# A change to a kernel

A Trainium2 kernel in Tile. Each change is traced through the code before it is run; then its result is given, and at the end why.

## The inputs

From the reference program:

~~~python
D_MODEL = 1024
BATCH = 1
SEQ = 1024
DEPTH = 1
DEC_BATCH = 8
DEC_SEQ = 1
PAST_LEN = 2048
PAGE_SIZE = 128
HEAD_DIM = 64
HEADS_PER_GROUP = 4
ATTN_GROUPS = ((128, 1), (512, 4), (2048, 16))
N_ATTN_GROUPS = len(ATTN_GROUPS)
ATTN_WIDTH = N_ATTN_GROUPS * HEADS_PER_GROUP * HEAD_DIM
ATTN_OUT_WIDTH = HEADS_PER_GROUP * HEAD_DIM
SSM_CH_PER_GROUP = 16
SSM_STATE = 64
SSM_WIDTH = D_MODEL // 2
SSM_GROUPS = SSM_WIDTH // SSM_CH_PER_GROUP
D_FF = 2816
DT_MIN = 0.01
DT_MAX = 0.1
RMS_EPS = 1e-6
Q_BLOCK = 128
COL_Q = SSM_WIDTH
COL_K = COL_Q + ATTN_WIDTH
COL_V = COL_K + ATTN_WIDTH
COL_GATE_SSM = COL_V + ATTN_WIDTH
COL_GATE_ATTN = COL_GATE_SSM + D_MODEL
IN_WIDTH = COL_GATE_ATTN + D_MODEL
kernel_name = "gated_s5_dilated_attn_macaron_step"
~~~

## The kernel

This version passes the check below. Parts that the changes do not touch are left out, as marked.

~~~python
import math
from contextlib import ExitStack
import numpy as np
import concourse.bass as bass
import concourse.tile as tile
from concourse import mybir
F32 = mybir.dt.float32
F32R = mybir.dt.float32r
I32 = mybir.dt.int32
AF = mybir.ActivationFunctionType
ALU = mybir.AluOpType
PSUM = bass.MemoryType.PSUM
D = 1024
KT = 8
NT = 1032
CH = 344
NCH = 3
DFF = 2816
NF = DFF // 128
EPS = 1e-6
NEG = -1e30
MAGIC = 12582912.0
WIN = (128, 512, 2048)
DIL = (1, 4, 16)
SB = 4
INS = ['x_prompt', 'x_sample', 'cache_kv_w128', 'cache_kv_w512', 'cache_kv_w2048', 'state_ssm_re', 'state_ssm_im',
       'g_ffn1', 'w1_gate', 'w1_up', 'w1_down', 'g_mix', 'w_in', 'g_q', 'g_k', 'ssm_a_re', 'ssm_a_im', 'ssm_log_dt',
       'ssm_b_re', 'ssm_b_im', 'ssm_c_re', 'ssm_c_im', 'ssm_d', 'w_glu', 'b_glu', 'w_ssm_proj', 'w_attn_proj', 'w_o',
       'g_ffn2', 'w2_gate', 'w2_up', 'w2_down']
OUTS = [(1, 1024, 1024), (8, 1, 1024), (1, 1, 128, 2, 4, 64), (1, 1, 512, 2, 4, 64), (1, 1, 1024, 2, 4, 64),
        (1, 1, 32, 64), (1, 1, 32, 64), (1, 8, 128, 2, 4, 64), (1, 8, 512, 2, 4, 64), (1, 8, 2048, 2, 4, 64),
        (1, 8, 32, 64), (1, 8, 32, 64)]
def st(a, d, n):
    return slice(a, a + d * (n - 1) + 1, d)
class Step:
    def __init__(s, tc, ins, outs):
        s.tc, s.nc, s.i, s.o = tc, tc.nc, ins, outs
        s.n = 0
    def consts(s):
        nc = s.nc
        ip = s.cst.tile([128, 128], I32, name="ip")
        nc.gpsimd.iota(ip, pattern=[[1, 128]], base=0, channel_multiplier=-1)
        s.ident = s.cst.tile([128, 128], F32, name="ident")
        nc.vector.tensor_scalar(s.ident, ip, 0.0, None, op0=ALU.is_equal)
        s.ones = s.cst.tile([128, 128], F32, name="ones")
        nc.vector.memset(s.ones, 1.0)
        s.bones = s.cst.tile([128, 128], F32, name="bones")
        nc.vector.memset(s.bones, 0.0)
        for h in range(2):
            nc.vector.memset(s.bones[64 * h:64 * h + 64, 64 * h:64 * h + 64], 1.0)
        s.eps = s.cst.tile([128, 1], F32, name="eps")
        nc.vector.memset(s.eps, EPS)
        s.gains = s.cst.tile([128, 3, KT], F32, name="gains")
        for z, nm in enumerate(('g_ffn1', 'g_mix', 'g_ffn2')):
            nc.scalar.dma_start(s.gains[:, z], s.i[nm].rearrange("o (k p) -> p (o k)", p=128))
        nc.vector.tensor_scalar(s.gains, s.gains, -0.5, None, op0=ALU.mult)
        s.gqk = s.cst.tile([128, 2, 3], F32, name="gqk")
        for z, nm in enumerate(('g_q', 'g_k')):
            for h in range(2):
                nc.scalar.dma_start(s.gqk[64 * h:64 * h + 64, z], s.i[nm].rearrange("o g d -> d (o g)"))
        nc.vector.tensor_scalar(s.gqk, s.gqk, -0.5, None, op0=ALU.mult)
        s.bglu = s.cst.tile([128, 4], F32, name="bglu")
        nc.scalar.dma_start(s.bglu, s.i['b_glu'].rearrange("o (m p) -> p (o m)", p=128))
        nc.vector.tensor_scalar(s.bglu, s.bglu, 0.5, None, op0=ALU.mult)
    def tables(s, name):
        s.tc.keep_in_program_order(s.nc.scalar.preload_act_table_set(name))
    def rsq(s, pool, p, scale, n=CH):
        nc = s.nc
        v = pool.tile([128, CH], F32, name="rv", bufs=2)
        nc.vector.tensor_scalar(v[:, :n], p, scale, EPS, op0=ALU.mult, op1=ALU.add)
        r0 = pool.tile([128, CH], F32, name="r0", bufs=2)
        nc.scalar.activation(r0[:, :n], p, AF.Ln, scale=scale, bias=s.eps)
        nc.scalar.activation(r0[:, :n], r0[:, :n], AF.Exp, scale=-0.5)
        nc.vector.tensor_mul(v[:, :n], v[:, :n], r0[:, :n])
        nc.vector.tensor_mul(v[:, :n], v[:, :n], r0[:, :n])
        nc.vector.scalar_tensor_tensor(v[:, :n], v[:, :n], 3.0, r0[:, :n], op0=ALU.subtract, op1=ALU.mult)
        return v
    def norm(s, pool, c, z, xT, ah, al):
        nc = s.nc
        s.tables("natural_log_exp_and_others")
        ss = pool.tile([128, CH], F32, name="ss", bufs=1)
        for k in range(KT):
            if k == 0:
                nc.scalar.activation(ss, xT[c][:, k], AF.Square)
            else:
                sq = pool.tile([128, CH], F32, name="sq", bufs=2)
                nc.scalar.activation(sq, xT[c][:, k], AF.Square)
                nc.vector.tensor_add(ss, ss, sq)
        p = s.pt.tile([128, 512], F32, name="pT")
        nc.tensor.matmul(p[:, :CH], s.ones, ss, start=True, stop=True)
        r = s.rsq(pool, p[:, :CH], 1.0 / D)
        for k in range(KT):
            xn = pool.tile([128, CH], F32, name="xn", bufs=2)
            nc.vector.scalar_tensor_tensor(xn, xT[c][:, k], s.gains[:, z, k:k + 1], r, op0=ALU.mult, op1=ALU.mult)
            nc.scalar.copy(ah[c][:, k], xn)
            nc.vector.tensor_sub(al[c][:, k], xn, ah[c][:, k])
    def loadw(s, src, k=KT):
        nc = s.nc
        raw = s.wp.tile([128, KT, 128], F32, name="raw", bufs=2)
        nc.sync.dma_start(raw[:, :k], src)
        s.shift()
        h = s.wp.tile([128, KT, 128], F32R, name="wh", bufs=4)
        l = s.wp.tile([128, KT, 128], F32R, name="wl", bufs=4)
        nc.scalar.copy(h[:, :k], raw[:, :k])
        nc.vector.tensor_sub(l[:, :k], raw[:, :k], h[:, :k])
        return h, l
    def colw(s, w, c0, k=KT):
        return s.loadw(w[0].rearrange("(k p) f -> p k f", p=128)[:, :, c0:c0 + 128], k)
    def mm3(s, p, W, A, kts, first=True, last=True):
        nc = s.nc
        h, l = W
        n = 3 * len(kts)
        i = 0
        for kw, ka in kts:
            for w, a in ((h, A[0]), (h, A[1]), (l, A[0])):
                nc.tensor.matmul(p, w[:, kw], a[:, ka], start=first and i == 0, stop=last and i == n - 1)
                i += 1
    def dense(s, W, c, kts=None, A=None):
        p = s.pm.tile([128, 512], F32, name="pm")
        s.mm3(p[:, :CH], W, A or (s.ah[c], s.al[c]), kts or [(k, k) for k in range(KT)])
        return p[:, :CH]
    def new_act(s):
        s.ah = [s.act.tile([128, KT, CH], F32R, name=f"ah{c}") for c in range(NCH)]
        s.al = [s.act.tile([128, KT, CH], F32R, name=f"al{c}") for c in range(NCH)]
    def ffn(s, hp, tmp, wg, wu, wd, xT, after, fill=None):
        nc = s.nc
        H = {}
        def gateup(f):
            Wg, Wu = s.colw(wg, 128 * f), s.colw(wu, 128 * f)
            hh = hp.tile([128, NCH, CH], F32R, name="hh")
            hl = hp.tile([128, NCH, CH], F32R, name="hl")
            for c in range(NCH):
                pg, pu = s.dense(Wg, c), s.dense(Wu, c)
                h = tmp.tile([128, CH], F32, name="h")
                nc.scalar.activation(h, pg, AF.Silu)
                nc.vector.tensor_mul(h, h, pu)
                nc.scalar.copy(hh[:, c], h)
                nc.vector.tensor_sub(hl[:, c], h, hh[:, c])
            H[f] = hh, hl
        def down(fs):
            W = [s.loadw(wd[0][128 * f:128 * f + 128, :].rearrange("p (m q) -> p m q", q=128)) for f in fs]
            last = fs[-1] == NF - 1
            if last:
                order = [(m, c) for c in range(NCH) for m in range(KT)]
            else:
                order = [(m, c) for m in range(KT) for c in range(NCH)]
            for m, c in order:
                p = s.pm.tile([128, 512], F32, name="pm")[:, :CH]
                for i, f in enumerate(fs):
                    s.mm3(p, W[i], H[f], [(m, c)], i == 0, i == len(fs) - 1)
                nc.vector.scalar_tensor_tensor(xT[c][:, m], p, 0.5, xT[c][:, m], op0=ALU.mult, op1=ALU.add)
                if last and m == KT - 1:
                    after(c)
        for f in range(0, NF, 2):
            gateup(f)
            gateup(f + 1)
            if f and f < NF - 2:
                down((f - 2, f - 1))
            if fill:
                fill(f // 2)
        down(range(NF - 4, NF))
    def pexp(s, out, x, t):
        V = s.nc.vector
        k, r, p, ki = t([128, 32]), t([128, 32]), t([128, 32]), t([128, 32], I32)
        V.tensor_scalar(x, x, -87.0, 88.0, op0=ALU.max, op1=ALU.min)
        V.tensor_scalar(k, x, 1 / math.log(2), MAGIC, op0=ALU.mult, op1=ALU.add)
        V.tensor_scalar(k, k, MAGIC, None, op0=ALU.subtract)
# ... lines 168 to 172 left out
        V.tensor_scalar(ki, k, 127.0, 8388608.0, op0=ALU.add, op1=ALU.mult)
        V.scalar_tensor_tensor(out, p, 1.0, ki.bitcast(F32), op0=ALU.add, op1=ALU.mult)
    def ssm_pools(s, pp, tp):
        def t(sh, dt=F32, pool=None):
            s.n += 1
            return (pool or tp).tile(sh, dt, name=f"st{s.n}")
        return t, lambda sh: t(sh, F32, pp)
    def poles(s, pool):
        s.PO = pool.tile([128, 41, 32], F32, name="PO", bufs=1)
        s.PW = s.PO[:, 0:18].rearrange("p (z k) g -> p z k g", z=2)
        s.ER, s.EI = s.PO[:, 18:28], s.PO[:, 28:38]
        s.rho, s.fr, s.fi = s.PO[:, 38], s.PO[:, 39], s.PO[:, 40]
    def ssm_poles(s, tp):
        nc, i = s.nc, s.i
        V = nc.vector
        t, _ = s.ssm_pools(tp, tp)
# ... lines 189 to 193 left out
        pa = s.pt.tile([128, 512], F32, name="pT")
# ... lines 195 to 207 left out
        V.tensor_scalar(k, k, MAGIC, None, op0=ALU.subtract)
        c1, c2 = 6.28125, float(np.float32(1.9350051879882812e-3))
# ... lines 210 to 214 left out
        nc.scalar.activation(cs, th, AF.Sin, scale=0.5)
        V.tensor_mul(cs, cs, cs)
        V.tensor_scalar(cs, cs, -2.0, 1.0, op0=ALU.mult, op1=ALU.add)
        PW = s.PW
# ... lines 219 to 223 left out
        def cmul(outr, outi, ar, ai, br, bi, n):
            V.tensor_mul(m1[:, :n], ar, br)
            V.tensor_mul(m2[:, :n], ai, bi)
            V.tensor_sub(outr, m1[:, :n], m2[:, :n])
            V.tensor_mul(m1[:, :n], ar, bi)
            V.tensor_mul(m2[:, :n], ai, br)
            V.tensor_add(outi, m1[:, :n], m2[:, :n])
# ... lines 231 to 234 left out
        ER, EI = s.ER, s.EI
# ... lines 236 to 269 left out
    def ssm_tables(s, tp, n):
        nc = s.nc
        P = nc.gpsimd
        if n == 0:
            s.ssm_poles(tp)
            return
        if n > 8:
            return
        for g0 in (4 * n - 4, 4 * n - 2):
            sl = slice(g0, g0 + 2)
            R = tp.tile([128, 2, 2, 128], F32, name="R", bufs=1)
            q1, q2 = tp.tile([128, 2, 64], F32, name="q1", bufs=1), tp.tile([128, 2, 64], F32, name="q2", bufs=1)
            CR, CI = R[:, :, 0], R[:, :, 1]
            P.tensor_copy(CR[:, :, 0], s.ER[:, 3, sl])
            P.tensor_copy(CI[:, :, 0], s.EI[:, 3, sl])
            L = 1
            while L < 128:
                sh = [128, 2, L]
                q = 3 + L.bit_length() - 1
                br, bi = s.ER[:, q, sl, None].to_broadcast(sh), s.EI[:, q, sl, None].to_broadcast(sh)
                P.tensor_mul(q1[:, :, :L], CR[:, :, :L], br)
                P.tensor_mul(q2[:, :, :L], CI[:, :, :L], bi)
                P.tensor_sub(CR[:, :, L:2 * L], q1[:, :, :L], q2[:, :, :L])
                P.tensor_mul(q1[:, :, :L], CR[:, :, :L], bi)
                P.tensor_mul(q2[:, :, :L], CI[:, :, :L], br)
                P.tensor_add(CI[:, :, L:2 * L], q1[:, :, :L], q2[:, :, :L])
                L *= 2
            nc.gpsimd.dma_start(s.r_d[:, sl], R)
    def ssm_setup(s, pp, tp):
        nc, i = s.nc, s.i
        V = nc.vector
# ... lines 301 to 326 left out
        for z, dst in ((0, s.C1), (1, s.C2)):
            pc = s.pt.tile([128, 512], F32, name="pT")
# ... lines 329 to 345 left out
        for z, dst in ((0, s.H), (1, HT)):
            pc = s.pt.tile([128, 512], F32, name="pT")
# ... lines 348 to 360 left out
    def ssm_batch(s, sp, bt):
        nc = s.nc
        V, P = nc.vector, nc.gpsimd
        g0 = 4 * bt
        sl = slice(g0, g0 + 4)
        def T(nm, sh, bufs=2):
            return sp.tile(sh, F32, name=nm, bufs=bufs)
        R = T("R", [128, 4, 2, 128])
        nc.sync.dma_start(R, s.r_d[:, sl])
        CR, CI = R[:, :, 0], R[:, :, 1]
        RH = T("RH", [128, 4, 128])
        P.tensor_copy(RH, s.rho[:, sl, None].to_broadcast([128, 4, 128]))
        P.memset(RH[:, :, 0:1], 0.0)
        def pw(z, n):
            return s.PW[:, z, 0:n, sl].rearrange("p k g -> p g k")[:, :, :, None].to_broadcast([128, 4, n, 16])
        def ch(x, n):
            return x[:, sl, None, :].to_broadcast([128, 4, n, 16])
        def mul(o, a, b):
            for g in range(4):
                V.tensor_mul(o[:, g], a[:, g], b[:, g])
        def flat(x, n):
            return x[:, :, :n].rearrange("p g k c -> p g (k c)")
        BP, CP = T("BP", [128, 4, 8, 16], 1), T("CP", [128, 4, 9, 16])
# ... lines 384 to 391 left out
        pb = s.pt.tile([128, 4, 128], F32, name="pT")
        for g in range(4):
            nc.tensor.transpose(pb[:, g], BP[:, g].rearrange("p k c -> p (k c)"), s.ident)
        BPT = T("BPT", [128, 4, 128])
        nc.scalar.copy(BPT, pb)
        p0 = s.pt.tile([16, 4, 128], F32, name="pT")
# ... lines 398 to 402 left out
        TT = T("TT", [128, 4, 128])
# ... lines 404 to 406 left out
        U = T("U", [128, 4, 144])
# ... lines 408 to 413 left out
        for h in range(2):
            hs = slice(2 * h, 2 * h + 2)
            gs = slice(g0 + 2 * h, g0 + 2 * h + 2)
            pv = s.pt.tile([128, 2, 144], F32, name="pT")
# ... lines 418 to 428 left out
        ZT = T("VT", [128, 4, 128], 1)
        nc.scalar.mul(ZT[0:64], z[64:128], -1.0)
        nc.scalar.copy(ZT[64:128], z[0:64])
        S = T("S", [128, 4, 137])
# ... lines 433 to 438 left out
        Y = T("Y", [128, 4, 136])
        for h in range(2):
            py = s.pt.tile([128, 2, 136], F32, name="pT")
# ... lines 442 to 448 left out
    def ssm_finish(s, sp):
        nc = s.nc
        p = s.pt.tile([128, 512], F32, name="pT")
        nc.tensor.transpose(p[:32, :128], s.fin, s.ident)
        f = sp.tile([32, 128], F32, name="finT", bufs=1)
        nc.vector.tensor_copy(f, p[:32, :128])
        nc.sync.dma_start(s.o[5][0, 0], f[:, 0:64])
        nc.sync.dma_start(s.o[6][0, 0], f[:, 64:128])
        p = s.pt.tile([128, 512], F32, name="pT")
        for q in range(2):
            nc.tensor.transpose(p[:, 128 * q:128 * q + 128], s.ns.rearrange("p b g -> p (b g)")[:, 128 * q:128 * q + 128], s.ident)
        f2 = sp.tile([128, 2, 128], F32, name="nsT", bufs=1)
        nc.vector.tensor_copy(f2, p[:, :256].rearrange("p (a b) -> p a b", a=2))
        for k in range(2):
            nc.sync.dma_start(s.o[10 + k][0].rearrange("b g p -> (b g) p").rearrange("(q r) p -> r q p", q=2),
                              f2[:, :, 64 * k:64 * k + 64])
    def att_setup(s, tp):
        nc = s.nc
        V = nc.vector
        ip, ev = tp.tile([128, 256], I32, name="aip"), tp.tile([128, 128], I32, name="aev")
        f = tp.tile([128, 256], F32, name="aif")
        s.m12, s.m3 = s.cst.tile([128, 256], F32, name="m12"), s.cst.tile([128, 128], F32, name="m3")
        nc.gpsimd.iota(ip, pattern=[[-1, 256]], base=128, channel_multiplier=1)
        V.tensor_copy(f, ip)
        V.tensor_scalar(s.m12, f, 0.0, NEG, op0=ALU.is_lt, op1=ALU.mult)
        V.tensor_scalar(f, f, 128.0, NEG, op0=ALU.is_gt, op1=ALU.mult)
# ... lines 475 to 477 left out
        V.tensor_scalar(s.m3, s.m3, NEG, None, op0=ALU.mult)
        V.tensor_add(s.m3, s.m3, s.m12[:, 128:256])
    def block(s, g, b):
        if g == 0:
            return slice(128 * b, 128 * b + 128)
        if g == 1:
            return st(b // 2 + 512 * (b % 2), 4, 128)
        return st(b, 8, 128)
    def keys(s, g, b):
        two = (b > 0) if g == 0 else (b % 2 == 1) if g == 1 else False
        if not two:
            return s.block(g, b), [b], s.m3 if g == 2 else s.m12[:, 128:]
        return (slice(128 * b - 128, 128 * b + 128) if g == 0 else st(b // 2, 4, 256)), [b - 1, b], s.m12
    def make_v(s, ap, hp, g, vT):
        nc = s.nc
        vx = ap.tile([128, 8, 192], F32, name="vx")
        nc.gpsimd.memset(vx[:, :, 64:128], 1.0)
        for hb in range(2):
            p = s.pt.tile([128, 4, 128], F32, name="pT")
            for b in range(4):
                nc.tensor.transpose(p[:, b], vT[:, s.block(g, 4 * hb + b)], s.ident)
            nc.scalar.copy(vx[:, 4 * hb:4 * hb + 4].rearrange("p b (x d) -> p b x d", d=64)[:, :, 0:3:2],
                           p.rearrange("p b (x d) -> p b x d", d=64))
        o = s.o[2 + g][0, 0]
        for b in range(8):
            src = vx[:, b].rearrange("p (x d) -> p x d", d=64)[:, 0:3:2]
            if g == 0:
                if b == 7:
                    nc.sync.dma_start(o[:, 1, 2 * hp:2 * hp + 2, :], src)
            elif g == 1:
                if b % 2:
                    nc.sync.dma_start(o[st(b // 2, 4, 128), 1, 2 * hp:2 * hp + 2, :], src)
            else:
                nc.sync.dma_start(o[st(b, 8, 128), 1, 2 * hp:2 * hp + 2, :], src)
        return vx
    def store_k(s, ap, hp, g, kT):
        nc = s.nc
        n = min(WIN[g], 1024) // 128
        o = s.o[2 + g][0, 0].rearrange("(b p) x h d -> p b x (h d)", p=128)
        for b0 in range(0, n, 4):
            nb = min(4, n - b0)
            p = s.pt.tile([128, 4, 128], F32, name="pT")
            for b in range(nb):
                t0 = 1024 - 128 * n + 128 * (b0 + b)
                nc.tensor.transpose(p[:, b], kT[:, t0:t0 + 128], s.ident)
            ko = ap.tile([128, 4, 128], F32, name="w", bufs=2)
            nc.vector.tensor_copy(ko[:, :nb], p[:, :nb])
            nc.sync.dma_start(o[:, b0:b0 + nb, 0, 128 * hp:128 * hp + 128], ko[:, :nb])
    def store_sample(s, ap, hp, g, qT, kT, vT):
        nc = s.nc
        sk = ap.tile([128, 3, 8], F32, name="sk")
        for z, x in enumerate((qT, kT, vT)):
            nc.vector.tensor_copy(sk[:, z], x[:, 1024:1032])
        p = s.pt.tile([128, 512], F32, name="pT")
        nc.tensor.transpose(p[:24, :128], sk.rearrange("p z b -> p (z b)"), s.ident)
        so = ap.tile([24, 128], F32, name="so")
        nc.vector.tensor_copy(so, p[:24, :128])
        c0 = 256 * g + 128 * hp
        nc.sync.dma_start(s.s_d.rearrange("z b f -> (z b) f")[:, c0:c0 + 128], so)
        for z in range(2):
            nc.sync.dma_start(s.o[7 + g][0, :, WIN[g] - 1, z, 2 * hp:2 * hp + 2, :],
                              so[8 * z + 8:8 * z + 16].rearrange("p (h d) -> p h d", d=64))
    def unit(s, ap, hp, g, qT, kT, vx):
        nc = s.nc
        V = nc.vector
        out = []
        for h in range(2):
            mx, nm = ap.tile([128, 8], F32, name="mx"), ap.tile([128, 8], F32, name="nm")
            num = ap.tile([128, 8, 128], F32, name="num", bufs=6)
            hs = slice(64 * h, 64 * h + 64)
            acc = None
            for b in range(8):
                ks, kb, mask = s.keys(g, b)
                nk = 128 * len(kb)
                p = s.pt.tile([128, 256], F32, name="pT")
                nc.tensor.matmul(p[:, :nk], qT[hs, s.block(g, b)], kT[hs, ks], start=True, stop=True)
                sm = ap.tile([128, 256], F32, name="sm", bufs=3)
                V.tensor_tensor_reduce(sm[:, :nk], p[:, :nk], mask, 0.125, -3.0e38, ALU.add, ALU.max, mx[:, b:b + 1])
                V.tensor_scalar(nm[:, b:b + 1], mx[:, b:b + 1], -1.0, None, op0=ALU.mult)
                nc.scalar.activation(sm[:, :nk], sm[:, :nk], AF.Exp, bias=nm[:, b:b + 1])
                pt = s.pt.tile([128, 2, 128], F32, name="pT")
                for i in range(len(kb)):
                    nc.tensor.transpose(pt[:, i], sm[:, 128 * i:128 * i + 128], s.ident)
                P = ap.tile([128, 2, 128], F32, name="P", bufs=3)
                (V.tensor_copy if b % 2 else nc.scalar.copy)(P[:, :len(kb)], pt[:, :len(kb)])
                if b % 4 == 0:
                    acc = s.pacc.tile([128, 4, 128], F32, name="acc")
                for i, k in enumerate(kb):
                    nc.tensor.matmul(acc[:, b % 4], vx[:, k, 64 * h:64 * h + 128], P[:, i], start=i == 0, stop=i == len(kb) - 1)
                if b % 4 == 3:
                    nc.scalar.copy(num[:, b - 3:b + 1], acc)
            pm = s.pt.tile([128, 512], F32, name="pT")
            nc.tensor.transpose(pm[:8, :128], mx, s.ident)
            mt = ap.tile([8, 128], F32, name="mt")
            V.tensor_copy(mt, pm[:8, :128])
            nc.sync.dma_start(s.m_d[hp * 2 + h, g], mt)
            out.append(num)
        return out
    def combine(s, ap, hp, nums):
        nc = s.nc
        V = nc.vector
        def view(t, g, hf):
            if g == 0:
                return t[:, 4 * hf:4 * hf + 4].rearrange("p b n -> p (b n)")
            if g == 1:
                return t.rearrange("p (r f) n -> p n r f", f=2)[:, :, :, hf]
            return t.rearrange("p j n -> p n j")[:, 64 * hf:64 * hf + 64]
        def nat(t, g):
            if g == 0:
                return t
            return t.rearrange("p (n r) -> p n r", r=4 * g)
        for h in range(2):
            for hf in range(2):
                mv = []
                for g in range(3):
                    m = ap.tile([128, 512], F32, name=f"mb{g}", bufs=1)
                    src = s.m_d[hp * 2 + h, g]
                    if g == 0:
                        sv = src[4 * hf:4 * hf + 4, :]
                    elif g == 1:
                        sv = src.rearrange("(r f) n -> f r n", f=2)[hf]
                    else:
                        sv = src[:, 64 * hf:64 * hf + 64]
                    a = sv.shape[0]
                    nc.sync.dma_start(m.rearrange("p (a n) -> p a n", a=a), sv[None].to_broadcast([128] + list(sv.shape)))
                    mv.append(m if g == 0 else m.rearrange("p (r n) -> p n r", r=a))
                mt = ap.tile([128, 512], F32, name="mtop", bufs=1)
                V.tensor_max(nat(mt, 1), nat(mv[0], 1), mv[1])
                V.tensor_max(nat(mt, 2), nat(mt, 2), mv[2])
                acc = ap.tile([128, 512], F32, name="cacc", bufs=1)
                for g in range(3):
                    w = ap.tile([128, 512], F32, name="w", bufs=2)
                    V.tensor_sub(nat(w, g), mv[g], nat(mt, g))
                    nc.scalar.activation(w, w, AF.Exp)
                    if g == 0:
                        V.tensor_mul(acc, w, view(nums[g][h], g, hf))
                    else:
                        V.tensor_mul(nat(w, g), nat(w, g), view(nums[g][h], g, hf))
                        V.tensor_add(acc, acc, w)
                r = ap.tile([128, 512], F32, name="mtop", bufs=1)
                a, b = (slice(0, 64), slice(64, 128)) if h == 0 else (slice(64, 128), slice(0, 64))
                V.reciprocal(r[a], acc[b])
                V.tensor_mul(s.ao[a, hp, 512 * hf:512 * hf + 512], r[a], acc[a])
    def sample_att(s, ap, hp):
        nc = s.nc
        V = nc.vector
        f0 = 128 * hp
        sc = ap.tile([128, 3, 16], F32, name="ssc", bufs=1)
        vs = []
        def big():
            return ap.tile([128, 8, 128], F32, name="num", bufs=6)
        for g in range(3):
# ... lines 630 to 633 left out
            V.tensor_mul(qb, qb, kt)
            V.tensor_reduce(sc[:, g], qb.rearrange("p b (h d) -> p (b h) d", d=64), op=ALU.add, axis=mybir.AxisListType.X)
        eq, ek = big(), big()
        for z, t in ((0, eq), (1, ek)):
            nc.sync.dma_start(t[:3], s.s_d[z].rearrange("b (g f) -> g b f", g=3)[:, :, f0:f0 + 128])
        V.tensor_mul(eq[:3], eq[:3], ek[:3])
        se = ap.tile([3, 16], F32, name="sse", bufs=1)
        V.tensor_reduce(se, eq[:3].rearrange("p b (h d) -> p (b h) d", d=64), op=ALU.add, axis=mybir.AxisListType.X)
        for g in range(3):
            vt = big()
            cv = s.i['cache_kv_w%d' % WIN[g]][0].rearrange("b (r e) x h d -> e r b x (h d)", e=DIL[g])[0]
            nc.sync.dma_start(vt, cv[:, :, 1, f0:f0 + 128])
            vs.append(vt)
        ev = big()
        nc.sync.dma_start(ev[:3], s.s_d[2].rearrange("b (g f) -> g b f", g=3)[:, :, f0:f0 + 128])
        ps = s.pt.tile([128, 512], F32, name="pT")
        for g in range(3):
            nc.tensor.transpose(ps[:16, 128 * g:128 * g + 128], sc[:, g], s.ident)
        nc.tensor.transpose(ps[:16, 384:387], se, s.ident[:3, :3])
        mx, dn = ap.tile([16, 1], F32, name="smx", bufs=1), ap.tile([16, 1], F32, name="sdn", bufs=1)
        V.tensor_reduce(mx, ps[:16, :387], op=ALU.max, axis=mybir.AxisListType.X)
        V.tensor_scalar(mx, mx, -0.125, None, op0=ALU.mult)
        P = ap.tile([16, 387], F32, name="sP", bufs=1)
        nc.scalar.activation(P, ps[:16, :387], AF.Exp, scale=0.125, bias=mx)
        V.tensor_reduce(dn, P, op=ALU.add, axis=mybir.AxisListType.X)
        V.reciprocal(dn, dn)
        V.tensor_scalar(P, P, dn, None, op0=ALU.mult)
        pt = s.pt.tile([128, 4, 16], F32, name="pT")
        for g in range(3):
            nc.tensor.transpose(pt[:, g], P[:, 128 * g:128 * g + 128], s.ident[:16, :16])
        nc.tensor.transpose(pt[:3, 3], P[:, 384:387], s.ident[:16, :16])
        PT = ap.tile([128, 4, 16], F32, name="sPT", bufs=1)
        V.tensor_copy(PT[:, 0:3], pt[:, 0:3])
        V.tensor_copy(PT[:3, 3], pt[:3, 3])
        po = s.pt.tile([128, 8, 2], F32, name="pT")
        for b in range(8):
            for g in range(3):
                nc.tensor.matmul(po[:, b], vs[g][:, b], PT[:, g, 2 * b:2 * b + 2], start=g == 0, stop=False)
            nc.tensor.matmul(po[:, b], ev[:3, b], PT[:3, 3, 2 * b:2 * b + 2], start=False, stop=True)
        for h in range(2):
            nc.vector.tensor_copy(s.ao[64 * h:64 * h + 64, hp, 1024:1032], po[64 * h:64 * h + 64, :, h])
    def run(s):
        tc, nc, i = s.tc, s.nc, s.i
        with ExitStack() as ctx:
            def pool(c, name, bufs=1, **kw):
                return c.enter_context(tc.tile_pool(name=name, bufs=bufs, reuse_waits="tile", **kw))
# ... lines 680 to 683 left out
            s.g_d = tc.dram_tile([16, 128, NCH, CH], F32, name="g_d")
            s.m_d = tc.dram_tile([4, 3, 8, 128], F32, name="m_d")
            s.p_d = tc.dram_tile([128, 41, 32], F32, name="p_d")
            s.r_d = tc.dram_tile([128, 32, 2, 128], F32, name="r_d")
            s.s_d = tc.dram_tile([3, 8, 768], F32, name="s_d")
            s.x_d = tc.dram_tile([NCH, 128, KT, CH], F32, name="x_d")
            s.cst = pool(ctx, "cst")
            s.wp = pool(ctx, "wp")
            s.act = pool(ctx, "act")
            def psum(c, a, b, n=0, acc=0):
                s.pm, s.pt = pool(c, "pm", a, space=PSUM), pool(c, "pt", b, space=PSUM)
                if n:
                    s.pn = pool(c, "pn", n, space=PSUM)
                    s.pacc = pool(c, "pacc", acc, space=PSUM)
            s.consts()
            copies = []
            for g in (2, 1, 0):
                for b in range(8):
                    n = WIN[g] - 1
                    for r0 in range(0, n, 256):
                        r1 = min(n, r0 + 256)
                        copies.append((s.o[7 + g][0, b, r0:r1].rearrange("r x h d -> r (x h d)"),
                                       i['cache_kv_w%d' % WIN[g]][0, b, r0 + 1:r1 + 1].rearrange("r x h d -> r (x h d)")))
            def shift():
                if copies:
                    tc.keep_in_program_order(nc.scalar.dma_start(*copies.pop(0)))
            s.shift = shift
            with ExitStack() as c1:
                psum(c1, 6, 2)
                xp, tmp = pool(c1, "xp"), pool(c1, "tmp", 2)
                xT = [xp.tile([128, KT, CH], F32, name=f"xT{c}") for c in range(NCH)]
                with ExitStack() as c_:
# ... lines 716 to 719 left out
                for c in range(NCH):
                    s.norm(tmp, c, 0, xT, s.ah, s.al)
                def after(c):
                    if c == 0:
                        s.new_act()
                    s.norm(tmp, c, 1, xT, s.ah, s.al)
                    nc.sync.dma_start(s.x_d[c], xT[c])
                s.ffn(hp, tmp, i['w1_gate'], i['w1_up'], i['w1_down'], xT, after, lambda n: s.ssm_tables(stp, n))
            with ExitStack() as c2:
                psum(c2, 3, 3, 1, 1)
                s.mix(c2)
            with ExitStack() as c4:
                psum(c4, 6, 2)
                xp = pool(c4, "xp2")
                xT = [xp.tile([128, KT, CH], F32, name=f"xT{c}") for c in range(NCH)]
                for c in range(NCH):
                    nc.sync.dma_start(xT[c], s.x_d[c])
                tmp = pool(c4, "tmp2", 2)
                mh, ml = s.ah, s.al
                s.new_act()
                for c in range(NCH):
                    for m in range(KT):
                        W = s.colw(i['w_o'], 128 * m)
                        p = s.dense(W, c, A=(mh[c], ml[c]))
                        nc.vector.scalar_tensor_tensor(xT[c][:, m], p, 0.5, xT[c][:, m], op0=ALU.mult, op1=ALU.add)
                    s.norm(tmp, c, 2, xT, s.ah, s.al)
                hpc = ExitStack()
                hp = pool(hpc, "hp2", 4)
                s.ffn(hp, tmp, i['w2_gate'], i['w2_up'], i['w2_down'], xT, lambda c: s.store_x(tmp, xT, c))
                while copies:
                    shift()
                hpc.close()
    def load_x(s, tmp, xT):
        nc = s.nc
        for b in range(9):
            n = 128 if b < 8 else 8
            xr = tmp.tile([128, D], F32, name="xr", bufs=2)
            nc.sync.dma_start(xr[:n], s.i['x_prompt'][0, 128 * b:128 * b + 128, :] if b < 8 else s.i['x_sample'][:, 0, :])
            for hf in range(2):
                p = s.pt.tile([128, 4, 128], F32, name="pT")
                for k in range(4):
                    nc.tensor.transpose(p[:, k, :n], xr[:n, (hf * 4 + k) * 128:(hf * 4 + k + 1) * 128], s.ident[:n, :n])
                c0 = 128 * b
                while c0 < 128 * b + n:
                    c = c0 // CH
                    c1 = min((c + 1) * CH, 128 * b + n)
                    (nc.vector.tensor_copy if hf else nc.scalar.copy)(
                        xT[c][:, 4 * hf:4 * hf + 4, c0 - c * CH:c1 - c * CH], p[:, :, c0 - 128 * b:c1 - 128 * b])
                    c0 = c1
    def store_x(s, tmp, xT, c):
        nc = s.nc
        y = s.o[0][0]
        if True:
            for t0 in range(0, CH, 128):
                n = min(128, CH - t0)
                xr = tmp.tile([128, D], F32, name="xr", bufs=1)
                for hf in range(2):
                    p = s.pt.tile([128, 4, 128], F32, name="pT")
                    for k in range(4):
                        nc.tensor.transpose(p[:n, k], xT[c][:, 4 * hf + k, t0:t0 + n], s.ident)
                    (nc.vector.tensor_copy if hf else nc.scalar.copy)(
                        xr[:n, 512 * hf:512 * hf + 512].rearrange("p (k q) -> p k q", q=128), p[:n])
                g0 = c * CH + t0
# ... lines 783 to 786 left out
    def gate(s, gp, m):
        nc = s.nc
        W = s.colw(s.i['w_in'], 2816 + 128 * m)
        for c in range(NCH):
            p = s.dense(W, c)
            g = gp.tile([128, CH], F32, name="gt", bufs=2)
            nc.scalar.activation(g, p, AF.Tanh, scale=0.5)
            nc.sync.dma_start(s.g_d[m][:, c], g)
    def qk_tile(s, ap, tmp, z, hp, g):
        nc = s.nc
        W = s.colw(s.i['w_in'], 512 + 768 * z + 256 * g + 128 * hp)
        t = ap.tile([128, NT], F32, name="qT" if z == 0 else "kT")
        for c in range(NCH):
            p = s.dense(W, c)
            tc_ = t[:, CH * c:CH * c + CH]
            nc.scalar.copy(tc_, p)
            sq = tmp.tile([128, CH], F32, name="hsq", bufs=1)
            nc.scalar.activation(sq, tc_, AF.Square)
            p2 = s.pn.tile([128, 512], F32, name="pn")
            nc.tensor.matmul(p2[:, :CH], s.bones, sq, start=True, stop=True)
            r = s.rsq(tmp, p2[:, :CH], 1.0 / 64)
            nc.vector.scalar_tensor_tensor(tc_, tc_, s.gqk[:, z, g:g + 1], r, op0=ALU.mult, op1=ALU.mult)
        return t
    def v_tile(s, ap, hp, g):
        W = s.colw(s.i['w_in'], 512 + 1536 + 256 * g + 128 * hp)
        t = ap.tile([128, NT], F32, name="vT", bufs=1)
        for c in range(NCH):
            s.nc.scalar.copy(t[:, CH * c:CH * c + CH], s.dense(W, c))
        return t
    def mix(s, ctx):
        tc, nc, i = s.tc, s.nc, s.i
        def pool(c, name, bufs=1, **kw):
            return c.enter_context(tc.tile_pool(name=name, bufs=bufs, reuse_waits="tile", **kw))
        with ExitStack() as c2:
            aop = pool(c2, "aop")
            s.ao = aop.tile([128, 2, NT], F32, name="ao")
            with ExitStack() as c_:
                s.att_setup(pool(c_, "atmp"))
            gp = pool(c2, "gp")
            with ExitStack() as c:
                up, kp = pool(c, "up", 2), pool(c, "kp")
                for m in range(4):
                    W = s.colw(i['w_in'], 128 * m)
                    ut, us = up.tile([128, 8, 128], F32, name="ut"), up.tile([128, 8], F32, name="us")
                    for ch in range(NCH):
                        p = s.dense(W, ch)
                        nn = 43 if ch < 2 else 42
                        nc.scalar.copy(ut[:, :, 43 * ch:43 * ch + nn].rearrange("p j n -> p n j"),
                                       p[:, :8 * nn].rearrange("p (n j) -> p n j", j=8))
                        if ch == 2:
                            nc.scalar.copy(us, p[:, 336:344])
                    for g in range(8):
                        dst = s.u_d[8 * m + g, 7, 0]
                        nc.sync.dma_start(bass.AP(tensor=dst.tensor, offset=dst.offset, ap=[[128, 16], [-2048, 8], [1, 128]]),
                                          ut[16 * g:16 * g + 16])
                    nc.sync.dma_start(s.us_d[128 * m:128 * m + 128], us)
                with ExitStack() as c_:
                    s.ssm_setup(kp, pool(c_, "ktmp"))
                s.tables("gelu_apprx_tanh_and_others")
                sp = pool(c, "sp", 2)
                for bt in range(8):
                    s.ssm_batch(sp, bt)
                    s.gate(gp, bt)
                s.ssm_finish(sp)
            s.tables("natural_log_exp_and_others")
            with ExitStack() as c:
                qp, ap, tmp = pool(c, "qp", 2), pool(c, "ap", 2), pool(c, "tmpq", 2)
                for hp in range(2):
                    nums = []
                    for g in range(3):
                        qT, kT, vT = s.qk_tile(qp, tmp, 0, hp, g), s.qk_tile(qp, tmp, 1, hp, g), s.v_tile(qp, hp, g)
                        vx = s.make_v(qp, hp, g, vT)
                        s.store_sample(ap, hp, g, qT, kT, vT)
                        s.store_k(ap, hp, g, kT)
                        nums.append(s.unit(ap, hp, g, qT, kT, vx))
                    s.combine(ap, hp, nums)
                for hp in range(2):
# ... lines 864 to 866 left out
            with ExitStack() as c:
                yp = pool(c, "yp")
                yn = yp.tile([128, 4, NT], F32, name="yn")
                s.new_act()
                tp = pool(c, "tp3", 2)
                for m in range(4):
                    yt = tp.tile([128, 8, 128], F32, name="yt", bufs=1)
# ... lines 874 to 877 left out
                    for ch in range(NCH):
                        y = yn[:, m, CH * ch:CH * ch + CH]
                        nc.scalar.copy(s.ah[ch][:, m], y)
                        nc.vector.tensor_sub(s.al[ch][:, m], y, s.ah[ch][:, m])
                gh, gl = yp.tile([128, 4, NT], F32R, name="gh"), yp.tile([128, 4, NT], F32R, name="gl")
                for m in range(4):
                    W = s.colw(i['w_glu'], 128 * m, 4)
                    for ch in range(NCH):
                        cs = slice(CH * ch, CH * ch + CH)
                        p = s.dense(W, ch, [(k, k) for k in range(4)])
                        t = tp.tile([128, CH], F32, name="sg")
                        nc.scalar.activation(t, p, AF.Tanh, bias=s.bglu[:, m:m + 1], scale=0.5)
                        nc.vector.scalar_tensor_tensor(t, t, 1.0, yn[:, m, cs], op0=ALU.add, op1=ALU.mult)
                        nc.scalar.mul(gh[:, m, cs], t, 0.5)
                        nc.vector.scalar_tensor_tensor(gl[:, m, cs], t, 0.5, gh[:, m, cs].bitcast(F32), op0=ALU.mult, op1=ALU.subtract)
                oh, ol = yp.tile([128, 2, NT], F32R, name="oh"), yp.tile([128, 2, NT], F32R, name="ol")
                for hp in range(2):
                    nc.scalar.copy(oh[:, hp], s.ao[:, hp])
                    nc.vector.tensor_sub(ol[:, hp], s.ao[:, hp], oh[:, hp])
                s.new_act()
                for m in range(KT):
                    gs, ga = tp.tile([128, NCH, CH], F32, name="gs", bufs=1), tp.tile([128, NCH, CH], F32, name="ga", bufs=1)
# ... lines 900 to 902 left out
                    for ch in range(NCH):
                        cs = slice(CH * ch, CH * ch + CH)
                        pa = s.dense(Ws, ch, [(k, k) for k in range(4)], (gh[:, :, cs], gl[:, :, cs]))
                        pb = s.dense(Wa, ch, [(k, k) for k in range(2)], (oh[:, :, cs], ol[:, :, cs]))
                        t = tp.tile([128, CH], F32, name="t1")
                        t2 = tp.tile([128, CH], F32, name="t2")
                        nc.vector.scalar_tensor_tensor(t, gs[:, ch], 1.0, pa, op0=ALU.add, op1=ALU.mult)
                        nc.vector.scalar_tensor_tensor(t2, ga[:, ch], 1.0, pb, op0=ALU.add, op1=ALU.mult)
                        nc.vector.tensor_add(t, t, t2)
                        nc.scalar.copy(s.ah[ch][:, m], t)
                        nc.vector.tensor_sub(s.al[ch][:, m], t, s.ah[ch][:, m])
def step_kernel(tc, *aps):
    ins = dict(zip(INS, aps[:len(INS)]))
    Step(tc, ins, aps[len(INS):]).run()
def kernel(**inputs):
    import concourse.bacc as _bacc
# ... lines 919 to 921 left out
    for name in INS:
        a = np.ascontiguousarray(inputs[name])
        arrays[f"in_{name}_dram"] = a
        args.append(nc.dram_tensor(f"in_{name}_dram", a.shape, mybir.dt.from_np(a.dtype), kind="ExternalInput").ap())
    for i, shape in enumerate(OUTS):
        args.append(nc.dram_tensor(f"out_{i}_dram", shape, F32, kind="ExternalOutput").ap())
    with tile.TileContext(nc) as tc:
        step_kernel(tc, *args)
    r = _run(nc, [arrays], core_ids=[0])
    return tuple(r.results[0][f"out_{i}_dram"] for i in range(len(OUTS)))
~~~

## The check

Each version is built for the chip and then run in the instruction-level simulator with its race detector on. The run must end, and the outputs must be finite and agree with the reference within bounds. A version can fail by a data race, a semaphore race, a deadlock, NaN or inf, wrong values, a read of memory that it has not written, or a refusal by the build. The simulator fills memory that was never written with NaN and refuses most reads of bytes that still belong to an earlier tile. Tile gives a tile its slot at its first write; tiles of one tag take their slots in the order in which the code first writes them, while other ready work may be reordered; a deadlock over slots is found when the kernel is built.

## Change 1, to the kernel above

~~~diff
--- before.py
+++ after.py
@@ -20,6 +20,8 @@
 EPS = 1e-6
 NEG = -1e30
 MAGIC = 12582912.0
+LN2 = math.log(2.0)
+RC = (0.9999999722595986, -0.5000001942512718, 0.3752462980896746, -0.31223542387747644)
 WIN = (128, 512, 2048)
 DIL = (1, 4, 16)
 SB = 4
@@ -50,34 +52,33 @@
             nc.vector.memset(s.bones[64 * h:64 * h + 64, 64 * h:64 * h + 64], 1.0)
         s.eps = s.cst.tile([128, 1], F32, name="eps")
         nc.vector.memset(s.eps, EPS)
+        s.seed = s.cst.tile([128, 1], F32, name="seed")
+        nc.vector.memset(s.seed, 0.5 * LN2 * (127.0 - 0.043035666))
         s.gains = s.cst.tile([128, 3, KT], F32, name="gains")
         for z, nm in enumerate(('g_ffn1', 'g_mix', 'g_ffn2')):
             nc.scalar.dma_start(s.gains[:, z], s.i[nm].rearrange("o (k p) -> p (o k)", p=128))
-        nc.vector.tensor_scalar(s.gains, s.gains, -0.5, None, op0=ALU.mult)
         s.gqk = s.cst.tile([128, 2, 3], F32, name="gqk")
         for z, nm in enumerate(('g_q', 'g_k')):
             for h in range(2):
                 nc.scalar.dma_start(s.gqk[64 * h:64 * h + 64, z], s.i[nm].rearrange("o g d -> d (o g)"))
-        nc.vector.tensor_scalar(s.gqk, s.gqk, -0.5, None, op0=ALU.mult)
         s.bglu = s.cst.tile([128, 4], F32, name="bglu")
         nc.scalar.dma_start(s.bglu, s.i['b_glu'].rearrange("o (m p) -> p (o m)", p=128))
         nc.vector.tensor_scalar(s.bglu, s.bglu, 0.5, None, op0=ALU.mult)
-    def tables(s, name):
-        s.tc.keep_in_program_order(s.nc.scalar.preload_act_table_set(name))
     def rsq(s, pool, p, scale, n=CH):
         nc = s.nc
-        v = pool.tile([128, CH], F32, name="rv", bufs=2)
-        nc.vector.tensor_scalar(v[:, :n], p, scale, EPS, op0=ALU.mult, op1=ALU.add)
-        r0 = pool.tile([128, CH], F32, name="r0", bufs=2)
-        nc.scalar.activation(r0[:, :n], p, AF.Ln, scale=scale, bias=s.eps)
-        nc.scalar.activation(r0[:, :n], r0[:, :n], AF.Exp, scale=-0.5)
-        nc.vector.tensor_mul(v[:, :n], v[:, :n], r0[:, :n])
-        nc.vector.tensor_mul(v[:, :n], v[:, :n], r0[:, :n])
-        nc.vector.scalar_tensor_tensor(v[:, :n], v[:, :n], 3.0, r0[:, :n], op0=ALU.subtract, op1=ALU.mult)
-        return v
+        v, r0, t, e = (pool.tile([128, CH], F32, name=f"rs{z}", bufs=1)[:, :n] for z in range(4))
+        nc.scalar.activation(v, p, AF.Identity, scale=scale, bias=s.eps)
+        nc.scalar.activation(r0, v.bitcast(I32), AF.Exp, scale=-0.5 * LN2 / 8388608.0, bias=s.seed)
+        nc.scalar.activation(t, r0, AF.Square)
+        nc.vector.tensor_mul(v, v, t)
+        nc.vector.tensor_scalar(e, v, 1.0, None, op0=ALU.subtract)
+        nc.vector.tensor_scalar(t, e, RC[3], RC[2], op0=ALU.mult, op1=ALU.add)
+        nc.vector.tensor_mul(t, t, e)
+        nc.vector.scalar_tensor_tensor(t, t, RC[1], e, op0=ALU.add, op1=ALU.mult)
+        nc.vector.scalar_tensor_tensor(e, t, RC[0], r0, op0=ALU.add, op1=ALU.mult)
+        return e
     def norm(s, pool, c, z, xT, ah, al):
         nc = s.nc
-        s.tables("natural_log_exp_and_others")
         ss = pool.tile([128, CH], F32, name="ss", bufs=1)
         for k in range(KT):
             if k == 0:
@@ -540,39 +541,41 @@
     def unit(s, ap, hp, g, qT, kT, vx):
         nc = s.nc
         V = nc.vector
-        out = []
+        mx, nm = ap.tile([128, 2, 8], F32, name="mx"), ap.tile([128, 2, 8], F32, name="nm")
+        num = [ap.tile([128, 8, 128], F32, name="num", bufs=6) for _ in range(2)]
+        for b in range(8):
+            ks, kb, mask = s.keys(g, b)
+            nb = len(kb)
+            nk = 128 * nb
+            p = s.ps.tile([128, 2, 256], F32, name="ps")
+            sm = ap.tile([128, 2, 256], F32, name="sm", bufs=2)
+            for h in range(2):
+                hs = slice(64 * h, 64 * h + 64)
+                nc.tensor.matmul(p[:, h, :nk], qT[hs, s.block(g, b)], kT[hs, ks], start=True, stop=True)
+            for h in range(2):
+                V.tensor_tensor_reduce(sm[:, h, :nk], p[:, h, :nk], mask, 0.125, -3.0e38, ALU.add, ALU.max, mx[:, h, b:b + 1])
+            V.tensor_scalar(nm[:, :, b], mx[:, :, b], -1.0, None, op0=ALU.mult)
+            for h in range(2):
+                nc.scalar.activation(sm[:, h, :nk], sm[:, h, :nk], AF.Exp, bias=nm[:, h, b:b + 1])
+            pt = s.pt.tile([128, 2, 2, 128], F32, name="pT")
+            for h in range(2):
+                for i in range(nb):
+                    nc.tensor.transpose(pt[:, h, i], sm[:, h, 128 * i:128 * i + 128], s.ident)
+            P = ap.tile([128, 2, 2, 128], F32, name="P", bufs=2)
+            (V.tensor_copy if b % 2 else nc.scalar.copy)(P[:, :, :nb], pt[:, :, :nb])
+            acc = s.pacc.tile([128, 2, 128], F32, name="acc")
+            for h in range(2):
+                for i, k in enumerate(kb):
+                    nc.tensor.matmul(acc[:, h], vx[:, k, 64 * h:64 * h + 128], P[:, h, i], start=i == 0, stop=i == nb - 1)
+            for h in range(2):
+                (nc.scalar.copy if h else V.tensor_copy)(num[h][:, b], acc[:, h])
+        pm = s.pt.tile([128, 512], F32, name="pT")
+        nc.tensor.transpose(pm[:16, :128], mx.rearrange("p h b -> p (h b)"), s.ident)
+        mt = ap.tile([16, 128], F32, name="mt")
+        V.tensor_copy(mt, pm[:16, :128])
         for h in range(2):
-            mx, nm = ap.tile([128, 8], F32, name="mx"), ap.tile([128, 8], F32, name="nm")
-            num = ap.tile([128, 8, 128], F32, name="num", bufs=6)
-            hs = slice(64 * h, 64 * h + 64)
-            acc = None
-            for b in range(8):
-                ks, kb, mask = s.keys(g, b)
-                nk = 128 * len(kb)
-                p = s.pt.tile([128, 256], F32, name="pT")
-                nc.tensor.matmul(p[:, :nk], qT[hs, s.block(g, b)], kT[hs, ks], start=True, stop=True)
-                sm = ap.tile([128, 256], F32, name="sm", bufs=3)
-                V.tensor_tensor_reduce(sm[:, :nk], p[:, :nk], mask, 0.125, -3.0e38, ALU.add, ALU.max, mx[:, b:b + 1])
-                V.tensor_scalar(nm[:, b:b + 1], mx[:, b:b + 1], -1.0, None, op0=ALU.mult)
-                nc.scalar.activation(sm[:, :nk], sm[:, :nk], AF.Exp, bias=nm[:, b:b + 1])
-                pt = s.pt.tile([128, 2, 128], F32, name="pT")
-                for i in range(len(kb)):
-                    nc.tensor.transpose(pt[:, i], sm[:, 128 * i:128 * i + 128], s.ident)
-                P = ap.tile([128, 2, 128], F32, name="P", bufs=3)
-                (V.tensor_copy if b % 2 else nc.scalar.copy)(P[:, :len(kb)], pt[:, :len(kb)])
-                if b % 4 == 0:
-                    acc = s.pacc.tile([128, 4, 128], F32, name="acc")
-                for i, k in enumerate(kb):
-                    nc.tensor.matmul(acc[:, b % 4], vx[:, k, 64 * h:64 * h + 128], P[:, i], start=i == 0, stop=i == len(kb) - 1)
-                if b % 4 == 3:
-                    nc.scalar.copy(num[:, b - 3:b + 1], acc)
-            pm = s.pt.tile([128, 512], F32, name="pT")
-            nc.tensor.transpose(pm[:8, :128], mx, s.ident)
-            mt = ap.tile([8, 128], F32, name="mt")
-            V.tensor_copy(mt, pm[:8, :128])
-            nc.sync.dma_start(s.m_d[hp * 2 + h, g], mt)
-            out.append(num)
-        return out
+            nc.sync.dma_start(s.m_d[hp * 2 + h, g], mt[8 * h:8 * h + 8])
+        return num
     def combine(s, ap, hp, nums):
         nc = s.nc
         V = nc.vector
@@ -690,11 +693,12 @@
             s.cst = pool(ctx, "cst")
             s.wp = pool(ctx, "wp")
             s.act = pool(ctx, "act")
-            def psum(c, a, b, n=0, acc=0):
+            def psum(c, a, b, n=0, acc=0, sc=0):
                 s.pm, s.pt = pool(c, "pm", a, space=PSUM), pool(c, "pt", b, space=PSUM)
                 if n:
                     s.pn = pool(c, "pn", n, space=PSUM)
                     s.pacc = pool(c, "pacc", acc, space=PSUM)
+                    s.ps = pool(c, "ps", sc, space=PSUM)
             s.consts()
             copies = []
             for g in (2, 1, 0):
@@ -726,7 +730,7 @@
                     nc.sync.dma_start(s.x_d[c], xT[c])
                 s.ffn(hp, tmp, i['w1_gate'], i['w1_up'], i['w1_down'], xT, after, lambda n: s.ssm_tables(stp, n))
             with ExitStack() as c2:
-                psum(c2, 3, 3, 1, 1)
+                psum(c2, 3, 1, 1, 1, 2)
                 s.mix(c2)
             with ExitStack() as c4:
                 psum(c4, 6, 2)
@@ -800,7 +804,7 @@
             p = s.dense(W, c)
             tc_ = t[:, CH * c:CH * c + CH]
             nc.scalar.copy(tc_, p)
-            sq = tmp.tile([128, CH], F32, name="hsq", bufs=1)
+            sq = tmp.tile([128, CH], F32, name="rs0", bufs=1)
             nc.scalar.activation(sq, tc_, AF.Square)
             p2 = s.pn.tile([128, 512], F32, name="pn")
             nc.tensor.matmul(p2[:, :CH], s.bones, sq, start=True, stop=True)
@@ -842,13 +846,11 @@
                     nc.sync.dma_start(s.us_d[128 * m:128 * m + 128], us)
                 with ExitStack() as c_:
                     s.ssm_setup(kp, pool(c_, "ktmp"))
-                s.tables("gelu_apprx_tanh_and_others")
                 sp = pool(c, "sp", 2)
                 for bt in range(8):
                     s.ssm_batch(sp, bt)
                     s.gate(gp, bt)
                 s.ssm_finish(sp)
-            s.tables("natural_log_exp_and_others")
             with ExitStack() as c:
                 qp, ap, tmp = pool(c, "qp", 2), pool(c, "ap", 2), pool(c, "tmpq", 2)
                 for hp in range(2):
~~~

### Trace

1. Hunks in order.
- Constants `LN2` and `RC` are added.
- `consts`: new SBUF tile `seed` [128,1]; the `-0.5` scaling of `gains` and `gqk` is removed.
- `tables` is removed; `rsq` is rewritten on tags `rs0`..`rs3` (bufs=1, [128,344]), with an `I32` view as input of `Exp`.
- `norm` loses its table preload.
- `unit`: both heads run per block; `p` is [128,2,256] in the new PSUM pool `ps`, `pt` is [128,2,2,128], `acc` is [128,2,128]; `sm` and `P` double in size with bufs=2; `mx` is [128,2,8], `mt` is [16,128].
- `psum` gains the pool `ps`; the mix call becomes pm 3, pt 1, pn 1, pacc 1, ps 2.
- `qk_tile`: `sq` moves to tag `rs0`.
- `mix` loses two table preloads.

2. Does the new `rsq` give +1/sqrt(v)? The old one returned (v·r0² − 3)·r0 = −2/sqrt(v), which the `-0.5` cancelled, so both must change together. The bits of v as an integer are about 2^23·(log2 v + 127 − σ), where σ = log2(1+m) − m lies in [0, 0.0861]. With the scale and `seed`, r0 = v^(-1/2)·2^((σ − 0.043)/2). So e = v·r0² − 1 lies within about ±0.030. The polynomial is t = RC3·e + RC2, then t·e, then (t + RC1)·e, then (t + RC0)·r0. This is the series of (1+e)^(-1/2), whose next term is 0.27·e⁴ ≈ 2e-7. Rounding of the integer to fp32 moves only r0, and e absorbs it. The sign is positive, which matches the unscaled gains. `seed` is written by `memset` in `consts` before any read. Whether ScalarE accepts an int32 input, the Trainium skill does not say; this stays a small open risk.

3. Can the bufs=1 tags lock up? In `qk_tile`, `sq` (tag `rs0`) is read by `matmul(p2[:, :CH], s.bones, sq, ...)`, and `v` (tag `rs0`) is first written from `p2` after that matmul, so the slot is free by then. The next chunk's `sq` needs `v` released; its last reader is `tensor_scalar(e, v, 1.0, ...)`, which does not depend on the next chunk. The returned `e` (`rs3`) is read by the eight `scalar_tensor_tensor` calls in `norm` before the next `rsq` rewrites the tag. No cycle forms.

4. Removed preloads. The Trainium skill (ScalarE: Activation LUTs) states that a compiler pass places a load before each activation needing one. The `keep_in_program_order` edges that go with them ordered no data. Identity, Square and Exp raise no new data dependency beyond the tiles Tile tracks.

5. PSUM banks in mix: 3 + 1 + 1 + 1 + 2 = 8 of 8. `p` is 2·256·4 = 2048 B, one bank. `pt` is 2·2·128·4 = 2048 B. `acc` is 1024 B, padded to a bank. With `pt` at one slot, no printed user may hold two `pT` tiles at once. In `unit` each `pt` is released by the copy into `P`; `make_v`, `store_k`, `store_sample` and `ssm_finish` copy each tile out before the next; in `sample_att`, `ps` is last read by the `Exp`, `pt` by the copies into `PT`, before `po`. The readers of `p0`, `pv`, `py` and `pc` are left out and are not judged.

6. SBUF in the attention phase, per partition. `sm`: 3·1024 = 3072 becomes 2·2048 = 4096. `P`: likewise +1024. `tmpq`: `rv`, `r0` and `hsq` took 5·1376 B and now take 4·1376 B, −1376. Net growth is about 0.7 KiB plus `seed`; the total cannot be formed from the printed lines. Tag `num` has 6 slots and 3·2 tiles live until `combine`, as many as fit.

7. The score matmuls. For h = 0, `qT[hs, ...]` and `kT[hs, ks]` cover partitions 0..63; for h = 1, partitions 64..127. K is 64 in both. The Trainium skill (TensorE: Matmul & The Clock Gate) states that the row tile position follows the operands' start partition and that matmuls in distinct row groups run concurrently, though they start and end in program order. So these are row tiles 0 and 64. By hand, hp = 0, g = 0:
- b = 0: nk = 128; h = 0 writes bytes 0..511 of the bank, h = 1 writes bytes 1024..1535.
- b = 4: nk = 256; bytes 0..1023 and 1024..2047.
- b = 7: the same as b = 4.
Both outputs have M = 128, so both span all four quadrants of the same bank of one tile `p`.

8. What orders the two? They are neighbours on TensorE: `for h in range(2): ... nc.tensor.matmul(p[:, h, :nk], ...)` has nothing between them. They write disjoint columns, and the second reads nothing the first produces. Tile gives two TensorE instructions on one bank of one tile queue order only, which does not suffice across row tiles of one tiling mode that write one bank quadrant; two live tiles never share a bank, but here the tile is one. The Trainium skill (PSUM — Partial Sum Buffer) states that different row tiles may not access one bank at once, that software must synchronise them, and that the collision was measured at four or more fp32 columns per matmul. Here there are 128 or 256. The old code gave each head's scores its own `pT` tile, with the slot release in between or a different bank; that separation goes with the removed block. The result is an unordered pair of writes into one PSUM bank, first at hp = 0, g = 0, b = 0.

9. Remaining accesses in `unit`. The second `start=True` on `p` clears bits only, and each score is a single matmul, so values survive. In `acc`, group h = 0 finishes its 1 or 2 matmuls before h = 1 starts, and all use K = 128 from partition 0, a single row tile. The copies out of `acc` run on VectorE (h = 0) and ScalarE (h = 1) on one bank; Tile serialises same-bank pairs of two engines within a tensor. The transposes into `pt` all start at partition 0. For nb = 1, only `sm[:, h, :128]`, `pt[:, :, :1]` and `P[:, h, 0]` are written and read. `nm[:, :, b]` reads both `mx[:, h, b]` after their reduces. The transposed `mx` has rows h·8 + b, so `mt[8 * h:8 * h + 8]` matches `m_d[hp * 2 + h, g]`, and `nums[g][h]` keeps its indexing.

10. Weighing. Arithmetic, bank count and indices close. A build refusal would come earlier, from the int32 activation input, SBUF space or `pt` at one slot in unseen lines, but no printed line shows one. The fault that the printed lines do show is the pair of row-tile matmuls sharing the bank of `p` in every block of `unit`. The forecast is a PSUM bank conflict reported as a data race at the first score pair.

Verdict before the run: it fails with a data race (chance of passing: 17 in 100).

### Result

The version failed with a data race.

~~~text
PsumBankConflict: PSUM bank conflict (core 0): PE WRITE(ps_10389) and the earlier PE WRITE(ps_10389) both use PSUM bank 6, partitions 0-31, and nothing orders them: the earlier instruction is PE instruction #6098 and engine PE is only synchronized with PE instructions through #6069. PSUM collision: two Tensor Engine matmuls from different row tiles (stationary operands at SBUF partitions 0 and 64, tiling mode 64x128) write the same PSUM bank quadrant (partitions 0-127 and 0-127) without ordering. The PE array runs different row tiles of one tiling mode concurrently; on trn2 this is NRT error 1004 (PSUM_COLLISION) at 4 or more fp32 columns per matmul and silently wrong sums at 1-2 columns.
Prior Instruction I-10391 :  PE Matmult out=[dt.float32@ps_10389_set:[[512, 128], [1, 128]]] in=[dt.float32@kT_10135_set:[[1032, 64], [1, 128]], dt.float32@qT_9995_set:[[1032, 64], [1, 128]]] start_tensor_calc=True stop_tensor_calc=True tile_size=(64, 128) tile_position=(0, 0) 
Current Instruction I-10392 :  PE Matmult out=[dt.float32@ps_10389_set+256:[[512, 128], [1, 128]]] in=[dt.float32@kT_10135_set+66048:[[1032, 64], [1, 128]], dt.float32@qT_9995_set+66048:[[1032, 64], [1, 128]]] start_tensor_calc=True stop_tensor_calc=True tile_size=(64, 128) tile_position=(64, 0)  update:S[PE_49]+=2
~~~

## Trying a fix

Steps 7 and 8 found this. `PE WRITE(ps_10389)` twice in bank 6 is the pair of head score matmuls, I-10391 at tile position (0, 0) and I-10392 at (64, 0), offset 256. The repair must give each head its own `ps` tile; no other printed line pairs heads this way.

~~~diff
--- before.py
+++ after.py
@@ -548,11 +548,11 @@
             nb = len(kb)
             nk = 128 * nb
-            p = s.ps.tile([128, 2, 256], F32, name="ps")
+            p = [s.ps.tile([128, 256], F32, name="ps") for _ in range(2)]
             sm = ap.tile([128, 2, 256], F32, name="sm", bufs=2)
             for h in range(2):
                 hs = slice(64 * h, 64 * h + 64)
-                nc.tensor.matmul(p[:, h, :nk], qT[hs, s.block(g, b)], kT[hs, ks], start=True, stop=True)
+                nc.tensor.matmul(p[h][:, :nk], qT[hs, s.block(g, b)], kT[hs, ks], start=True, stop=True)
             for h in range(2):
-                V.tensor_tensor_reduce(sm[:, h, :nk], p[:, h, :nk], mask, 0.125, -3.0e38, ALU.add, ALU.max, mx[:, h, b:b + 1])
+                V.tensor_tensor_reduce(sm[:, h, :nk], p[h][:, :nk], mask, 0.125, -3.0e38, ALU.add, ALU.max, mx[:, h, b:b + 1])
             V.tensor_scalar(nm[:, :, b], mx[:, :, b], -1.0, None, op0=ALU.mult)
             for h in range(2):
~~~

Each 1 KiB tile is padded to a bank, so the two slots of `ps` hold one head each and the total stays 8 banks. A later block's matmul waits for the reduce that read its slot, and that reduce waited for the earlier matmul, so reuse is ordered. Both slots free without needing a later block, so no cycle forms. The build already accepted `pt` at one slot. What remains is a fault or wrong value after this point that the first one hid. Chance of passing: 88 in 100.

The patched version passed the check.

The run confirms the repair in the simulator, race detector on; the patched version was not run on a chip. The patch cures the fault: the two heads' scores now lie in different banks. The "must" before the patch is too strong: a wait of the second matmul for the first one's completion would also order the two writes. It gives up a whole spare slot of `ps`: the next block's scores wait for this block's reduces, where change 1 let two blocks hold score tiles at once. The processing of both heads per block stays, and no printed line shows another place to mend.

## Why change 1 failed

The rule comes from the message and the Trainium skill (PSUM — Partial Sum Buffer), which agree: different row tiles of one tiling mode may not write one bank quadrant at once, and software must order them. In the original kernel each score matmul had its own `pT` tile, so two live ones lay in different banks and reuse of a bank waited on the slot's release.

A chip would be affected too: the same page reports error 1004 at four or more fp32 columns (not run here).

The trace in hindsight. The forecast was right, by the right cause. Steps 7 and 8 decided it, and they hold. One figure is short: step 6 leaves out `mx` and `nm`, which grow by 64 B each over their two slots, so the net growth is 1024 + 1024 − 1376 + 128 = 800 B plus `seed`, nearer 0.8 KiB; nothing rests on it. The message shows 128 columns read at step 1 from offset 0 of `qT` and `kT`, which gives g = 0, b = 0; that hp is 0 is likely, not named. The trace named no second fault, and none showed. The patched version keeps the `I32` activation input, `pt` at one slot and the SBUF growth, so the doubts of steps 2, 5 and 6 close in the simulator. Step 5 stopped at left-out lines without guessing, and step 6 formed no total.

To carry over. When a change merges matmul outputs into one PSUM tile, compare the start partitions of the operands: matmuls from different row tiles (here partitions 0 and 64) of one tiling mode that write the same PSUM bank quadrant need separate PSUM tiles, or a wait or an explicit drain that orders them beyond queue order, even with disjoint columns. After splitting a tile, recount the banks, and the slots that each round now takes.
